# A change to a kernel

A Trainium2 kernel in raw Bass for eight cores. Each change is traced through the code before it is run; then its result is given, and at the end why.

## The inputs

From the reference program:

~~~python
D_MODEL = 1024
BATCH = 32
SEQ = 2048
DEPTH = 1
MIX_W = D_MODEL
POOL_W = (3 * D_MODEL) // 8
SSM_W = (3 * D_MODEL) // 8
ATT_W = D_MODEL - POOL_W - SSM_W
IN_W = 2 * MIX_W
POOL_WINDOWS = (2, 4, 8, 16)
POOL_GROUPS = len(POOL_WINDOWS)
POOL_GW = POOL_W // POOL_GROUPS
SSM_GROUP = 16
SSM_NG = SSM_W // SSM_GROUP
SSM_N = 64
DT_MIN = 1e-3
DT_MAX = 1e-1
N_MEM = 256
MEM_HEADS = 4
MEM_HD = ATT_W // MEM_HEADS
EPS = 1e-6
def setup_inputs(seed: int = 0) -> dict:
    key = jax.random.key(seed)
    ks = jax.random.split(key, 20)
    f32 = jnp.float32
    nrm = lambda k, shape, s: jax.random.normal(k, shape, f32) * s
    n_idx = jnp.arange(SSM_N, dtype=f32)
    a_re = -0.5 + nrm(ks[5], (DEPTH, SSM_NG, SSM_N), 1e-2)
    a_im = math.pi * n_idx[None, None, :] + nrm(ks[6], (DEPTH, SSM_NG, SSM_N), 1e-2)
    log_dt = jax.random.uniform(ks[7], (DEPTH, SSM_NG), f32, math.log(DT_MIN), math.log(DT_MAX))
    return {
        "x": nrm(ks[0], (BATCH, SEQ, D_MODEL), 1.0),
        "mem": nrm(ks[1], (BATCH, N_MEM, D_MODEL), 1.0),
        "g_pre": 1.0 + nrm(ks[2], (DEPTH, D_MODEL), 0.02),
        "w_in": nrm(ks[3], (DEPTH, D_MODEL, IN_W), D_MODEL ** -0.5),
        "w_pool": nrm(ks[4], (DEPTH, POOL_GROUPS, POOL_GW, POOL_GW), POOL_GW ** -0.5),
        "pool_scale": 1.0 + nrm(ks[8], (DEPTH, POOL_W), 0.02),
        "a_re": a_re,
        "a_im": a_im,
        "log_dt": log_dt,
        "b_re": nrm(ks[9], (DEPTH, SSM_NG, SSM_N, SSM_GROUP), (2 * SSM_GROUP) ** -0.5),
        "b_im": nrm(ks[10], (DEPTH, SSM_NG, SSM_N, SSM_GROUP), (2 * SSM_GROUP) ** -0.5),
        "c_re": nrm(ks[11], (DEPTH, SSM_NG, SSM_GROUP, SSM_N), (2 * SSM_N) ** -0.5),
        "c_im": nrm(ks[12], (DEPTH, SSM_NG, SSM_GROUP, SSM_N), (2 * SSM_N) ** -0.5),
        "d_skip": nrm(ks[13], (DEPTH, SSM_W), 1.0),
        "w_glu": nrm(ks[14], (DEPTH, SSM_W, 2 * SSM_W), SSM_W ** -0.5),
        "g_mem": 1.0 + nrm(ks[15], (DEPTH, D_MODEL), 0.02),
        "w_kv": nrm(ks[16], (DEPTH, D_MODEL, 2 * ATT_W), D_MODEL ** -0.5),
        "w_out": nrm(ks[17], (DEPTH, MIX_W, D_MODEL), MIX_W ** -0.5),
        "g_post": 1.0 + nrm(ks[18], (DEPTH, D_MODEL), 0.02),
    }
~~~

## The kernel

This version passes the check below. Parts that the changes do not touch are left out, as marked.

~~~python
import contextlib
import math
import numpy as np
import concourse.bass as bass
import concourse.mybir as mybir
from concourse.bass_utils import run_bass_kernel_spmd
F32 = mybir.dt.float32
BF16 = mybir.dt.bfloat16
AF = mybir.ActivationFunctionType
ALU = mybir.AluOpType
N_CORES = 8
D = 1024
SSM_W = 384
ATT_W = 256
WINDOWS = (2, 4, 8, 16)
N_MEM = 256
EPS = 1e-6
Q = 8
T = 1024
M = T // Q
GATES = (6, 0, 7, 1, 2, 3, 4, 5)
class Area:
    def __init__(self, base):
        self.base = base
        self.tensor = base.tensor
        self.off0 = base.offset
        self.pstep = base.ap[0][0]
        self.n = base.ap[-1][1]
    def v(self, dims=None, off=0, p0=0, np_=128):
        if dims is None:
            dims = [[1, self.n]]
        return bass.AP(self.tensor, self.off0 + p0 * self.pstep + off,
                       [[self.pstep, np_]] + [list(d) for d in dims])
class Sig:
    def __init__(self, nc, es, name, keys, unit=1):
        self.sem = es.enter_context(nc.semaphore(name))
        self.pos = {k: (i + 1) * unit for i, k in enumerate(keys)}
    def at(self, *key):
        return self.pos[key]
def build_nc(NB, L):
    nc = bass.Bass("TRN2", target_bir_lowering=False)
    NT = L // T
    tiles = [(b, i) for b in range(NB) for i in range(NT)]
    N = len(tiles)
    def din(name, shape):
        return nc.dram_tensor(name, list(shape), F32, kind="ExternalInput").ap()
# ... lines 47 to 64 left out
    out_d = nc.dram_tensor("out", [NB, L, D], F32, kind="ExternalOutput").ap()
    with contextlib.ExitStack() as es:
        def raw(name, n, dt):
            return es.enter_context(nc.sbuf_tensor(name, [128, n], dt))
        def sb(name, n, dt):
            return Area(raw(name, n, dt)[:])
# ... lines 71 to 78 left out
        rQ = sb("rQ", 12, F32)
        gpost = sb("gpost", 1024, F32)
        identb = sb("identb", 128, BF16)
        shift = sb("shift", 240, BF16)
# ... lines 83 to 96 left out
        PT = Area(PT_t[:].bitcast(BF16))
# ... lines 98 to 100 left out
        st_in = sb("st_in", 12, F32)
        st_out = sb("st_out", 8, F32)
        Hc = sb("Hc", 24, F32)
        late = raw("late", 11312, F32)
        lpos = [0]
        def carve(n, dt, reset=False):
            if reset:
                lpos[0] = 0
            w = n if dt == F32 else n // 2
            c0 = lpos[0]
            lpos[0] += w
            assert lpos[0] <= 11312, lpos[0]
            base = late[:, c0:c0 + w]
            return Area(base if dt == F32 else base.bitcast(dt))
        wo = carve(8 * 1024, BF16)
        xr = [carve(1024, F32) for _ in range(2)]
        t1f = carve(1024, F32)
        t1b = Area(t1f.base.bitcast(BF16))
        T1 = carve(2 * 4 * 129, F32)
        T2 = carve(516, F32)
        T3 = carve(516, F32)
        Hs = [carve(2 * 512, BF16) for _ in range(2)]
        SB = carve(1056, F32)
        SS = [Area(SA_t[:]), SB]
# ... lines 125 to 144 left out
        ps = es.enter_context(nc.psum_tensor("ps_all", [128, 4096], F32))
        tr = [Area(ps[:, 512 * k:512 * k + 512].bitcast(BF16)) for k in range(2)]
        pS = Area(ps[:, 0:1024])
        pA = Area(ps[:, 1024:2048])
        pB = Area(ps[:, 2048:3072])
        pX = Area(ps[:, 3072:4096])
        def sig(name, keys, unit=1):
            return Sig(nc, es, name, [k if isinstance(k, tuple) else (k,) for k in keys], unit)
# ... lines 153 to 159 left out
        U = range(4)
# ... lines 161 to 237 left out
        att_g = sig("att_gated", [(n, a) for n in tn for a in range(2)])
        omm = sig("out_matmul", [(n, k) for n in tn for k in range(8)])
        o_sq = sig("out_sq", [(n, k) for n in tn for k in range(8)])
        o_ms = sig("out_ms", [(n, k) for n in tn for k in range(8)])
        o_r = sig("out_rstd", [(n, k) for n in tn for k in range(8)])
        o_n = sig("out_normed", [(n, k) for n in tn for k in range(8)])
        o_add = sig("out_added", [(n, k) for n in tn for k in range(8)])
        xr_ld = [sig(f"xr{k}_ld", [(n, j) for n in tn for j in range(k, 8, 2)], 16) for k in range(2)]
        out_st = [sig(f"out{k}_st", [(n, j) for n in tn for j in range(k, 8, 2)], 16) for k in range(2)]
        def rows(d, n, j):
            b, i = tiles[n]
            return d[b, i * T:(i + 1) * T, :].rearrange("(m j) d -> j m d", j=Q)[j]
        def pool_rows(k):
            return ((0, 96 * k, 96), (96, 288 + 32 * k, 32))
        def sync_program(e):
            def load(buf, src, s, dims=None, off=0, np_=128):
                e.dma_start(out=buf.v(dims, off=off, np_=np_), in_=src).then_inc(s.sem, 16)
            def load_front(front):
                q = fpos[front]
                kind, n, j = front
                if q >= 3:
                    e.wait_ge(fr_h.sem, fr_h.at(*fronts[q - 3]))
                src = rows(x_d, n, j) if kind == "x" else mem_d[n, j * 128:(j + 1) * 128, :]
                e.dma_start(out=xn[q % 3].v(), in_=src).then_inc(x_ld[q % 3].sem, 16)
            def load_residual(n, j):
                s = out_st[j % 2]
                if j >= 2:
                    e.wait_ge(s.sem, s.at(n, j - 2))
                elif n > 0:
                    e.wait_ge(s.sem, s.at(n - 1, 6 + j))
                e.dma_start(out=xr[j % 2].v(), in_=rows(x_d, n, j)).then_inc(xr_ld[j % 2].sem, 16)
            def store(n, j):
                e.wait_ge(o_add.sem, o_add.at(n, j))
                e.dma_start(out=rows(out_d, n, j), in_=xr[j % 2].v()).then_inc(out_st[j % 2].sem, 16)
            for k in ("ldt", "are", "aim"):
                load(sm[k], sm_d[k], sm_ld)
# ... lines 274 to 278 left out
            load(ctab, ctab_d, small_ld)
            load(gpost, gpost_d.partition_broadcast(128), small_ld)
            load(wps, w_pool_d, misc_ld, np_=96)
            load(psc, pscale_d.partition_broadcast(96), misc_ld, np_=96)
# ... lines 283 to 315 left out
        def scalar_program(e):
            def load_w(p):
                hf, dc = divmod(p, 8)
                e.dma_start(out=stage[p % 4].v(), in_=w_in_d[dc * 128:(dc + 1) * 128, hf * 1024:(hf + 1) * 1024]
                            ).then_inc(w_ld[p % 4].sem, 16)
            def cast_w(p):
                hf, dc = divmod(p, 8)
                e.wait_ge(w_ld[p % 4].sem, w_ld[p % 4].at(p // 4))
                m = 640 if hf == 0 else 1024
                e.activation(out=wi.v([[1, m]], off=dc * 2048 + hf * 1024), in_=stage[p % 4].v([[1, m]]), func=AF.Copy,
                             scale=small.v([[1, 1]], off=dc)).then_inc(w_cast.sem, 1)
            def square(front):
# ... lines 328 to 336 left out
                elif q > 10 and fronts[q - 1][2] == 7:
                    e.wait_ge(o_add.sem, o_add.at(fronts[q - 1][1] - 1, 7))
                unused = yaT if q < 10 else t1b
                e.activation(out=unused.v([[1, 1024]]), in_=xn[q % 3].v(), func=AF.Square,
                             accum_out=st_in.v([[1, 1]], off=4 * (q % 3))).then_inc(fr_sq.sem, 1)
            def hT_copy(n, j):
                e.wait_ge(fr_t.sem, fr_t.at("x", n, j))
                e.activation(out=hT.v([[1024, 8], [1, 128]], off=j * 128), in_=tr[j % 2].v([[128, 8], [1, 128]]),
                             func=AF.Copy).then_inc(hT_cp.sem, 1)
            def glu_tanh(n, u):
                e.wait_ge(glu_mm.sem, glu_mm.at(n, u))
                if u > 0:
                    e.wait_ge(glu_m.sem, glu_m.at(n, u - 1))
                else:
                    e.wait_ge(rout.sem, rout.at(n, 2, 7))
                e.activation(out=T2.v([[1, 512]]), in_=pX.v([[1, 512]], off=512), func=AF.Tanh,
                             scale=0.5).then_inc(glu_t.sem, 1)
            def q_copy(n, a):
                e.wait_ge(qmm.sem, qmm.at(n, a))
                if n > 0 and a == 0:
                    e.wait_ge(pool_g.sem, pool_g.at(n - 1, 2))
                e.activation(out=qT.v([[1, 1024]], off=1024 * a), in_=(pB if a else pA).v(),
                             func=AF.Copy).then_inc(q_cp.sem, 1)
            def ug_copy(n, c):
                e.wait_ge(utr.sem, utr.at(n, c))
                if n > 0 and c == 0:
                    e.wait_ge(glu_mm.sem, glu_mm.at(n - 1, 5))
                e.activation(out=Ug[c].v(), in_=tr[c % 2].v(), func=AF.Copy).then_inc(ug_cp.sem, 1)
            def score_exp(n, u, mc):
                e.wait_ge(smm.sem, smm.at(n, u, mc))
                if u > 0 and mc == 0:
                    e.wait_ge(pvmm.sem, pvmm.at(n, u - 1))
                elif u == 0 and mc == 0 and n > 0:
                    e.wait_ge(att_g.sem, att_g.at(n - 1, 1))
                e.activation(out=PT.v([[1, 1024]], off=1024 * mc), in_=pS.v(), func=AF.Exp).then_inc(pexp.sem, 1)
            def den_inverse(n, u):
                e.wait_ge(pvmm.sem, pvmm.at(n, u))
                if u > 0:
                    e.wait_ge(ya.sem, ya.at(n, u - 1, 1))
                e.activation(out=ld.v(np_=64), in_=pX.v([[1, 512]], p0=64, np_=64), func=AF.Ln).then_inc(den.sem, 1)
                e.activation(out=ld.v(p0=64, np_=64), in_=pX.v([[1, 512]], off=512, np_=64),
                             func=AF.Ln).then_inc(den.sem, 1)
                e.wait_ge(den.sem, den.at(n, u, 1))
                e.activation(out=ld.v(), in_=ld.v(), func=AF.Exp, scale=-1.0).then_inc(den.sem, 1)
            def out_square(n, j):
                e.wait_ge(omm.sem, omm.at(n, j))
                if j >= 2:
                    e.wait_ge(o_n.sem, o_n.at(n, j - 2))
                if j > 0:
                    e.wait_ge(o_sq.sem, o_sq.at(n, j - 1))
                e.activation(out=hb[0].v(), in_=(pB if j % 2 else pA).v(), func=AF.Square,
                             accum_out=st_out.v([[1, 1]], off=4 * (j % 2))).then_inc(o_sq.sem, 1)
            def y_gelu(n, c):
                e.wait_ge(ymm.sem, ymm.at(n, c))
                if c == 0:
                    e.wait_ge(utr.sem, utr.at(n, 2))
                e.activation(out=Um.v([[16, 8], [384, 8], [1, 16]], off=c * 128),
                             in_=pX.v([[128, 8], [16, 8], [1, 16]]), func=AF.Gelu_apprx_tanh).then_inc(gelu.sem, 1)
            def yg_copy(n, c):
                e.wait_ge(ytr.sem, ytr.at(n, c))
                e.activation(out=Ug[c].v(), in_=tr[(c + 1) % 2].v(), func=AF.Copy).then_inc(yg_cp.sem, 1)
            def decay_rows(n, c):
                if c > 0:
                    e.wait_ge(rout.sem, rout.at(n, c - 1, 7))
                elif n > 0:
                    e.wait_ge(ssm_g.sem, ssm_g.at(n - 1, 5))
                e.activation(out=T3.v([[129, 4], [1, 128]], off=1), in_=rQ.v([[1, 4], [0, 128]], off=4 * c),
                             func=AF.Copy).then_inc(decay.sem, 1)
            def pool_copy(n, k):
                e.wait_ge(pmm.sem, pmm.at(n, k))
                if k == 0:
                    e.wait_ge(halo.sem, halo.at(n))
                e.activation(out=Up.v([[1, 1024]], off=k * 1056 + 32), in_=(pB if k == 1 else pA).v([[1, 128], [128, 8]]),
                             func=AF.Copy).then_inc(pool_cp.sem, 1)
            def gate_silu(n, k):
                c = GATES[k]
                e.wait_ge(gmm.sem, gmm.at(n, k))
                if c == 6:
                    e.wait_ge(pvmm.sem, pvmm.at(n, 3))
                elif c == 7:
                    e.wait_ge(att_g.sem, att_g.at(n, 0))
                out = attg.v() if c >= 6 else Gt.v([[1, 1024]], off=c * 1024)
                e.activation(out=out, in_=(pA if k % 2 else pB).v(), func=AF.Silu).then_inc(gate.sem, 1)
            def kT_copy(b):
                e.wait_ge(kvmm.sem, kvmm.at(b, 0))
                e.activation(out=kT.v(), in_=pX.v([[1, 512]]), func=AF.Copy, scale=0.125).then_inc(kT_cp.sem, 1)
            def square_ahead(n):
                q = fpos["x", n, 7] + 1 if n > 0 else 10
                for k in range(3):
                    square(fronts[q + k])
            for p in range(4):
                load_w(p)
# ... lines 429 to 443 left out
            def fold_copy(dc):
                e.wait_ge(fold_mm.sem, fold_mm.at(dc))
                for gi0, o, off, dims in ((0, 0, 0, [[96, 3], [1, 96]]), (3, 96, 288, [[32, 3], [1, 32]])):
                    e.activation(out=wi.v([[128, 3], [1, dims[1][1]]], off=dc * 2048 + 640 + o),
                                 in_=pX.v(dims, off=512 * (dc % 2) + off), func=AF.Copy,
                                 scale=small.v([[1, 1]], off=dc)).then_inc(fold_cp.sem, 1)
            for dc in range(8):
                cast_w(dc)
                e.wait_ge(foldT.sem, foldT.at(dc))
                if dc >= 2:
                    e.wait_ge(fold_mm.sem, fold_mm.at(dc - 2))
                e.activation(out=wT[dc % 2].v(np_=96), in_=pA.v([[1, 512]], off=512 * (dc % 2), np_=96),
                             func=AF.Copy).then_inc(foldT_cp.sem, 1)
                e.wait_ge(w_cast.sem, w_cast.at(dc))
# ... lines 458 to 577 left out
        def vector_program(e):
            cnt = [0]
            def tt(out, a, b, op, done=None):
                if cnt[0]:
                    e.wait_ge(vset.sem, cnt[0])
                if done is None:
                    e.tensor_tensor(out=out, in0=a, in1=b, op=op).then_inc(vset.sem, 1)
                    cnt[0] += 1
                else:
                    e.tensor_tensor(out=out, in0=a, in1=b, op=op).then_inc(done.sem, 1)
            def ts(out, a, s, op):
                if cnt[0]:
                    e.wait_ge(vset.sem, cnt[0])
                e.tensor_scalar(out=out, in0=a, scalar1=s, scalar2=None, op0=op).then_inc(vset.sem, 1)
                cnt[0] += 1
            def fill(out, val):
                e.memset(out, val).then_inc(vset.sem, 1)
                cnt[0] += 1
            def cp(out, a):
                if cnt[0]:
                    e.wait_ge(vset.sem, cnt[0])
                e.tensor_copy(out=out, in_=a).then_inc(vset.sem, 1)
                cnt[0] += 1
            t1, t2 = sm["t1"], sm["t2"]
            def cmul(outr, outi, ar_, ai_, br_, bi_, m1, m2):
                tt(m1, ar_, br_, ALU.mult)
                tt(m2, ai_, bi_, ALU.mult)
                tt(outr, m1, m2, ALU.subtract)
                tt(m1, ar_, bi_, ALU.mult)
                tt(m2, ai_, br_, ALU.mult)
                tt(outi, m1, m2, ALU.add)
            def csquare(cr, ci_):
                tt(t1.v(), cr.v(), cr.v(), ALU.mult)
                tt(t2.v(), ci_.v(), ci_.v(), ALU.mult)
                tt(ci_.v(), cr.v(), ci_.v(), ALU.mult)
                ts(ci_.v(), ci_.v(), 2.0, ALU.mult)
                tt(cr.v(), t1.v(), t2.v(), ALU.subtract)
            def h_scale(front):
                q = fpos[front]
                e.wait_ge(fr_r.sem, fr_r.at(*front))
                if q >= 2:
                    e.wait_ge(fr_t.sem, fr_t.at(*fronts[q - 2]))
                e.tensor_scalar(out=hb[q % 2].v(), in0=xn[q % 3].v(), scalar1=st_in.v([[1, 1]], off=4 * (q % 3) + 2),
                                scalar2=None, op0=ALU.mult).then_inc(fr_h.sem, 1)
            def u_copy(n, j):
                e.wait_ge(umm.sem, umm.at(n, j))
                e.tensor_copy(out=Um.v([[128, 24], [1, 16]], off=16 * j),
                              in_=pB.v([[16, 24], [1, 16]], off=512 * (j % 2))).then_inc(um_cp.sem, 1)
            def glu_mult(n, u):
                e.wait_ge(glu_t.sem, glu_t.at(n, u))
                if u > 0:
                    e.wait_ge(ssm_g.sem, ssm_g.at(n, u - 1))
                e.scalar_tensor_tensor(out=T3.v([[1, 512]]), in0=T2.v([[1, 512]]), scalar=1.0, in1=pX.v([[1, 512]]),
                                       op0=ALU.add, op1=ALU.mult).then_inc(glu_m.sem, 1)
            def carry_in(n, c):
                dst = T1.v([[516, 2], [129, 4], [1, 1]])
                if c > 0:
                    e.wait_ge(rout.sem, rout.at(n, c - 1, 7))
                elif n > 0:
                    e.wait_ge(rout.sem, rout.at(n - 1, 2, 7))
                    e.wait_ge(ssm_g.sem, ssm_g.at(n - 1, 5))
                else:
                    e.wait_ge(w3_cp.sem, w3_cp.at(1))
                    e.wait_ge(kmm.sem, kmm.at(2))
                e.memset(T3.v([[129, 4], [1, 1]]), 0.0).then_inc(car_in.sem, 1)
                if tiles[n][1] == 0:
                    e.memset(dst, 0.0).then_inc(car_in.sem, 1)
                else:
                    e.tensor_copy(out=dst, in_=Hc.v([[12, 2], [1, 4], [1, 1]], off=4 * c)).then_inc(car_in.sem, 1)
            def rotate_in(n, c):
                d = [[128, 4], [1, 128]]
                g = [[129, 4], [1, 128]]
                xre, xim = pX.v(d), pX.v(d, off=512)
                cs, sn = cosT.v(g, off=516 * c + 1), sinT.v(g, off=516 * c + 1)
                a, re, im = T2.v(d), T1.v(g, off=1), T1.v(g, off=517)
                e.wait_ge(xmm.sem, xmm.at(n, c))
                if c > 0:
                    e.wait_ge(rout.sem, rout.at(n, c - 1, 7))
                e.tensor_tensor(out=re, in0=xim, in1=sn, op=ALU.mult).then_inc(rin.sem, 1)
                e.tensor_tensor(out=a, in0=xre, in1=cs, op=ALU.mult).then_inc(rin.sem, 1)
                e.wait_ge(rin.sem, rin.at(n, c, 1))
                e.tensor_tensor(out=re, in0=a, in1=re, op=ALU.add).then_inc(rin.sem, 1)
                e.tensor_tensor(out=im, in0=xre, in1=sn, op=ALU.mult).then_inc(rin.sem, 1)
                e.wait_ge(rin.sem, rin.at(n, c, 2))
                e.tensor_tensor(out=a, in0=xim, in1=cs, op=ALU.mult).then_inc(rin.sem, 1)
                e.wait_ge(rin.sem, rin.at(n, c, 4))
                e.tensor_tensor(out=im, in0=a, in1=im, op=ALU.subtract).then_inc(rin.sem, 1)
            def scans(n, c):
                e.wait_ge(rin.sem, rin.at(n, c, 5))
                e.wait_ge(car_in.sem, car_in.at(n, c, 1))
                e.wait_ge(decay.sem, decay.at(n, c))
                for part in range(2):
                    g = T1.v([[1, 516]], off=516 * part)
                    e.tensor_tensor_scan(out=g, data0=T3.v(), data1=g, initial=0.0, op0=ALU.mult,
                                         op1=ALU.add).then_inc(scan.sem, 1)
            def rotate_out(n, c):
                gr, gi = T1.v([[1, 516]]), T1.v([[1, 516]], off=516)
                cs, sn = cosT.v([[1, 516]], off=516 * c), sinT.v([[1, 516]], off=516 * c)
                g = [[129, 4], [1, 128]]
                one = [[129, 4], [1, 1]]
                e.wait_ge(scan.sem, scan.at(n, c, 1))
                if c == 2:
                    e.wait_ge(ymm.sem, ymm.at(n, 0))
                for part, (p, q_, op) in enumerate(((cs, sn, ALU.subtract), (sn, cs, ALU.add))):
                    if part == 1:
                        e.wait_ge(rout.sem, rout.at(n, c, 3))
                    e.tensor_tensor(out=T2.v(), in0=gr, in1=p, op=ALU.mult).then_inc(rout.sem, 1)
                    e.tensor_tensor(out=T3.v(), in0=gi, in1=q_, op=ALU.mult).then_inc(rout.sem, 1)
                    e.wait_ge(rout.sem, rout.at(n, c, 4 * part + 1))
                    e.tensor_tensor(out=Hs[c % 2].v([[128, 4], [1, 128]], off=512 * part), in0=T2.v(g), in1=T3.v(g),
                                    op=op).then_inc(rout.sem, 1)
                    e.tensor_tensor(out=Hc.v([[1, 4], [1, 1]], off=12 * part + 4 * c), in0=T2.v(one, off=128),
                                    in1=T3.v(one, off=128), op=op).then_inc(rout.sem, 1)
            def out_norm(n, j):
                e.wait_ge(o_r.sem, o_r.at(n, j))
                if j > 0:
                    e.wait_ge(o_add.sem, o_add.at(n, j - 1))
                elif n > 0:
                    e.wait_ge(o_add.sem, o_add.at(n - 1, 7))
                e.scalar_tensor_tensor(out=t1f.v(), in0=(pB if j % 2 else pA).v(),
                                       scalar=st_out.v([[1, 1]], off=4 * (j % 2) + 2), in1=gpost.v(), op0=ALU.mult,
                                       op1=ALU.mult).then_inc(o_n.sem, 1)
            def att_scale(n, u):
                a, half = divmod(u, 2)
                e.wait_ge(den.sem, den.at(n, u, 2))
                if u == 0 and n > 0:
                    e.wait_ge(att_g.sem, att_g.at(n - 1, 1))
                for hh in range(2):
                    e.tensor_tensor(out=yaT.v([[1, 512]], off=1024 * a + 512 * half, p0=64 * hh, np_=64),
                                    in0=pX.v([[1, 512]], off=512 * hh, p0=64 * hh, np_=64),
                                    in1=ld.v(p0=64 * hh, np_=64), op=ALU.mult).then_inc(ya.sem, 1)
            def window_sum(n, k):
                e.wait_ge(pool_cp.sem, pool_cp.at(n, k))
                if k == 2:
                    e.wait_ge(pool_g.sem, pool_g.at(n, 0))
                elif n > 0:
                    e.wait_ge(pool_g.sem, pool_g.at(n - 1, 2))
                for h, (p0, np_, w) in enumerate(((0, 96, WINDOWS[k]), (96, 32, 16))):
                    e.tensor_tensor_scan(out=SS[k % 2].v([[1, 1040]], p0=p0, np_=np_),
                                         data0=Up.v([[1, 1040]], off=k * 1056 + 16, p0=p0, np_=np_),
                                         data1=Up.v([[1, 1040]], off=k * 1056 + 16 - w, p0=p0, np_=np_), initial=0.0,
                                         op0=ALU.add, op1=ALU.subtract).then_inc(wsum.sem, 1)
                e.wait_ge(wsum.sem, wsum.at(n, k, 1))
                S = SS[k % 2]
                if tiles[n][1] == 0:
                    e.tensor_tensor(out=S.v([[1, 16]], off=16), in0=S.v([[1, 16]], off=16),
                                    in1=ctab.v([[1, 16]], off=16 * k), op=ALU.mult).then_inc(wedge.sem, 1)
                    e.wait_ge(wedge.sem, wedge.at(tiles[n][0], k))
                e.scalar_tensor_tensor(out=S.v([[1, 1024]], off=16), in0=S.v([[1, 1024]], off=16),
                                       scalar=small.v([[1, 1]], off=16 + k), in1=Up.v([[1, 1024]], off=k * 1056 + 32),
                                       op0=ALU.mult, op1=ALU.subtract).then_inc(pdiff.sem, 1)
            def mem_copy(b):
                for j in range(2):
                    e.wait_ge(fr_t.sem, fr_t.at("m", b, j))
                    e.tensor_tensor(out=Um.v([[256, 8], [1, 128]], off=j * 128), in0=tr[j].v([[128, 8], [1, 128]]),
                                    in1=small.v([[1, 8], [0, 128]], off=8), op=ALU.mult).then_inc(memT_cp.sem, 1)
            def V_copy(b):
                e.wait_ge(kvmm.sem, kvmm.at(b, 1))
                for hh in range(2):
                    for mc in range(2):
                        e.tensor_copy(out=Vv.v([[512, 2], [1, 64]], off=(2 * hh + mc) * 128 + 64 * hh),
                                      in_=pX.v([[128, 2], [1, 64]], off=512 + 256 * mc + 64 * hh)).then_inc(V_cp.sem, 1)
            fill(sm["hp"].v([[1, 1]]), math.pi / 2)
            fill(small.v([[1, 1]], off=20), -0.5)
            F = 12
            one_, lam_r, lam_i = [[1, F]], Lr.v([[1, F]], off=F), Li.v([[1, F]], off=F)
# ... lines 744 to 766 left out
            def double_tables(m):
                w = min(m, 129 - m)
                prb, pib = pr.v([[1, 12], [0, w]]), pi_.v([[1, 12], [0, w]])
                c0, s0 = cosT.v([[129, 12], [1, w]]), sinT.v([[129, 12], [1, w]])
                c1, s1 = cosT.v([[129, 12], [1, w]], off=m), sinT.v([[129, 12], [1, w]], off=m)
                cmul(c1, s1, c0, s0, prb, pib, tA.v([[w, 12], [1, w]]), tB.v([[w, 12], [1, w]]))
                if m < 128:
                    csquare(pr, pi_)
            def powers(k):
                cmul(Lr.v(one_, off=k * F), Li.v(one_, off=k * F), Lr.v(one_, off=(k - 1) * F),
                     Li.v(one_, off=(k - 1) * F), lam_r, lam_i, t1.v(), t2.v())
# ... lines 778 to 787 left out
            lm1, dn, cr, ci_ = sm["ai"], sm["dt"], sm["cr"], sm["ci"]
            ts(lm1.v(), lam_r, -1.0, ALU.add)
            tt(t1.v(), sm["are"].v(), sm["are"].v(), ALU.mult)
            tt(t2.v(), sm["aim"].v(), sm["aim"].v(), ALU.mult)
            tt(dn.v(), t1.v(), t2.v(), ALU.add)
            e.wait_ge(vset.sem, cnt[0])
            e.reciprocal(out=dn.v(), in_=dn.v()).then_inc(vset.sem, 1)
            cnt[0] += 1
            tt(t1.v(), lm1.v(), sm["are"].v(), ALU.mult)
            tt(t2.v(), lam_i, sm["aim"].v(), ALU.mult)
            tt(cr.v(), t1.v(), t2.v(), ALU.add)
            tt(cr.v(), cr.v(), dn.v(), ALU.mult)
            tt(t1.v(), lam_i, sm["are"].v(), ALU.mult)
# ... lines 801 to 810 left out
            def w1_tables(half):
                o = 6 * half
                er, ei = Er.v([[1, 6], [12, 8], [0, 16]], off=o), Ei.v([[1, 6], [12, 8], [0, 16]], off=o)
                br = smb["bre"].v([[16, 6], [0, 8], [1, 16]], off=16 * o)
                bi = smb["bim"].v([[16, 6], [0, 8], [1, 16]], off=16 * o)
                d = [[128, 6], [16, 8], [1, 16]]
                cmul(Wr.v(d, off=128 * o), Wi.v(d, off=128 * o), er, ei, br, bi, tA.v(d), tB.v(d))
                e.wait_ge(vset.sem, cnt[0])
                e.nop().then_inc(wr_ready.sem, 1)
# ... lines 820 to 852 left out
            tt(Dg.v(d16, np_=16), identf.v([[0, 24], [1, 16]], np_=16), dsk.v([[1, 24], [0, 16]], np_=16), ALU.mult)
            e.wait_ge(vset.sem, cnt[0])
            for r in range(3):
                e.wait_ge(kmm.sem, kmm.at(r))
                e.tensor_tensor(out=Kb.v([[128, 8], [1, 16]], off=1024 * r, np_=16),
                                in0=pX.v([[128, 8], [1, 16]], np_=16), in1=Dg.v([[16, 8], [1, 16]], off=128 * r, np_=16),
                                op=ALU.add).then_inc(k_cp.sem, 1)
                e.tensor_copy(out=Kb.v([[128, 8], [1, 112]], off=1024 * r + 16, np_=16),
                              in_=pX.v([[128, 8], [1, 112]], off=16, np_=16)).then_inc(k_cp.sem, 1)
            window_sum(0, 0)
            e.wait_ge(k_cp.sem, k_cp.at(5))
            window_sum(0, 1)
            window_sum(0, 2)
            for c in range(3):
                carry_in(0, c)
                rotate_in(0, c)
                scans(0, c)
                rotate_out(0, c)
            for k in range(3):
                e.wait_ge(wo_ld.sem, wo_ld.at(7))
                e.tensor_scalar(out=wo.v([[1, 1024]], off=(3 + k) * 1024), in0=wo.v([[1, 1024]], off=(3 + k) * 1024),
                                scalar1=0.5, scalar2=None, op0=ALU.mult).then_inc(wo_scaled.sem, 1)
            def ahead(n):
                q = fpos["x", n, 7] + 1 if n > 0 else 10
                h_scale(fronts[q])
                h_scale(fronts[q + 1])
            if N > 1:
                ahead(0)
            for n in range(1, N):
                if tiles[n][1] == 0:
                    mem_copy(tiles[n][0])
                    h_scale(("x", n, 0))
                    h_scale(("x", n, 1))
                    V_copy(tiles[n][0])
                for j in range(8):
                    if j + 2 < 8:
                        h_scale(("x", n, j + 2))
                    if j >= 1:
                        u_copy(n, j - 1)
                        if j <= 6:
                            glu_mult(n - 1, j - 1)
                u_copy(n, 7)
                carry_in(n, 0)
                rotate_in(n, 0)
                out_norm(n - 1, 0)
                scans(n, 0)
                out_norm(n - 1, 1)
                att_scale(n, 0)
                rotate_out(n, 0)
                out_norm(n - 1, 2)
                out_norm(n - 1, 3)
                att_scale(n, 1)
                carry_in(n, 1)
                rotate_in(n, 1)
                out_norm(n - 1, 4)
                scans(n, 1)
                out_norm(n - 1, 5)
                att_scale(n, 2)
                rotate_out(n, 1)
                out_norm(n - 1, 6)
                att_scale(n, 3)
                out_norm(n - 1, 7)
                carry_in(n, 2)
                window_sum(n, 0)
                rotate_in(n, 2)
                scans(n, 2)
                window_sum(n, 1)
                rotate_out(n, 2)
                window_sum(n, 2)
                if n + 1 < N:
                    ahead(n)
            for u in range(6):
                glu_mult(N - 1, u)
            for j in range(8):
                out_norm(N - 1, j)
        def gpsimd_program(e):
            def front_rstd(front):
                q = fpos[front]
                o = 4 * (q % 3)
                e.wait_ge(fr_sq.sem, fr_sq.at(*front))
                e.tensor_scalar(out=st_in.v([[1, 1]], off=o + 1), in0=st_in.v([[1, 1]], off=o), scalar1=1.0 / D,
                                scalar2=EPS, op0=ALU.mult, op1=ALU.add).then_inc(fr_ms.sem, 1)
                e.wait_ge(fr_ms.sem, fr_ms.at(*front))
                e.tensor_tensor(out=st_in.v([[1, 1]], off=o + 2), in0=st_in.v([[1, 1]], off=o + 1),
                                in1=small.v([[1, 1]], off=20), op=ALU.pow).then_inc(fr_r.sem, 1)
            def ssm_gate(n, u):
                c, h = divmod(u, 2)
                e.wait_ge(glu_m.sem, glu_m.at(n, u))
                gv = Gt.v([[1, 512]], off=(3 + c) * 1024 + 512 * h)
                e.tensor_tensor(out=gv, in0=T3.v([[1, 512]]), in1=gv, op=ALU.mult).then_inc(ssm_g.sem, 1)
            def out_row(n, j):
                o = 4 * (j % 2)
                e.wait_ge(o_sq.sem, o_sq.at(n, j))
                e.tensor_scalar(out=st_out.v([[1, 1]], off=o + 1), in0=st_out.v([[1, 1]], off=o), scalar1=1.0 / D,
                                scalar2=EPS, op0=ALU.mult, op1=ALU.add).then_inc(o_ms.sem, 1)
                e.wait_ge(o_ms.sem, o_ms.at(n, j))
                e.tensor_tensor(out=st_out.v([[1, 1]], off=o + 2), in0=st_out.v([[1, 1]], off=o + 1),
                                in1=small.v([[1, 1]], off=20), op=ALU.pow).then_inc(o_r.sem, 1)
            def residual(n, j):
                e.wait_ge(o_n.sem, o_n.at(n, j))
                e.wait_ge(xr_ld[j % 2].sem, xr_ld[j % 2].at(n, j))
                e.tensor_tensor(out=xr[j % 2].v(), in0=xr[j % 2].v(), in1=t1f.v(), op=ALU.add).then_inc(o_add.sem, 1)
            def pool_gate(n, k):
                e.wait_ge(pdiff.sem, pdiff.at(n, k))
                e.wait_ge(gate.sem, gate.at(n, GATES.index(k)))
                gv = Gt.v([[128, 8], [1, 128]], off=k * 1024)
                e.tensor_tensor(out=gv, in0=SS[k % 2].v([[1, 8], [8, 128]], off=16), in1=gv,
                                op=ALU.mult).then_inc(pool_g.sem, 1)
            def att_gate(n, a):
                e.wait_ge(gate.sem, gate.at(n, GATES.index(6 + a)))
                e.wait_ge(ya.sem, ya.at(n, 3, 1))
                e.tensor_tensor(out=Gt.v([[1, 1024]], off=(6 + a) * 1024), in0=yaT.v([[1, 1024]], off=1024 * a),
                                in1=attg.v(), op=ALU.mult).then_inc(att_g.sem, 1)
            def halo_move(n):
                e.wait_ge(pdiff.sem, pdiff.at(n, 2))
                if tiles[n + 1][1] == 0:
                    e.memset(Up.v([[1056, 3], [1, 16]], off=16), 0.0).then_inc(halo.sem, 1)
                else:
                    e.tensor_copy(out=Up.v([[1056, 3], [1, 16]], off=16),
                                  in_=Up.v([[1056, 3], [1, 16]], off=1040)).then_inc(halo.sem, 1)
            e.memset(Vv.v(), 1.0).then_inc(Vones.sem, 1)
            e.memset(shift.v(), 0.0).then_inc(shift_set.sem, 1)
            for j in range(3):
                front_rstd(("x", 0, j))
            e.wait_ge(shift_set.sem, 1)
            e.tensor_copy(out=shift.v([[1, 16]], off=112, np_=16), in_=identf.v([[1, 16]], np_=16)).then_inc(
                shift_set.sem, 1)
            for dc in range(8):
                e.dma_start(out=wkv.v([[1, 512]], off=dc * 512), in_=w_kv_d[dc * 128:(dc + 1) * 128, :]).then_inc(
                    wkv_ld.sem, 16)
            for c in range(3):
                e.dma_start(out=wg.v([[1, 768]], off=c * 768), in_=w_glu_d[c * 128:(c + 1) * 128, :]).then_inc(
                    wg_ld.sem, 16)
            for j in range(3, 8):
                front_rstd(("x", 0, j))
            front_rstd(("m", 0, 0))
            front_rstd(("m", 0, 1))
            e.wait_ge(fold_cp.sem, fold_cp.at(15))
            e.memset(Up.v([[1056, 3], [1, 32]]), 0.0).then_inc(halo.sem, 1)
            def ahead(n):
                q = fpos["x", n, 7] + 1 if n > 0 else 10
                for k in range(3):
                    front_rstd(fronts[q + k])
            att_gate(0, 0)
            att_gate(0, 1)
            e.wait_ge(kmm.sem, kmm.at(2))
            e.wait_ge(w3_cp.sem, w3_cp.at(1))
            e.wait_ge(t_cp.sem, t_cp.at(2))
            for c in range(8):
                e.dma_start(out=wo.v([[1, 1024]], off=c * 1024), in_=w_out_d[c * 128:(c + 1) * 128, :]).then_inc(
                    wo_ld.sem, 16)
            for k in range(3):
                pool_gate(0, k)
            if N > 1:
                halo_move(0)
                ahead(0)
            for n in range(1, N):
                if tiles[n][1] == 0:
                    front_rstd(("x", n, 1))
                    front_rstd(("x", n, 2))
                for j in range(8):
                    if j + 3 < 8:
                        front_rstd(("x", n, j + 3))
                    if 1 <= j <= 6:
                        ssm_gate(n - 1, j - 1)
                for j in range(8):
                    out_row(n - 1, j)
                    residual(n - 1, j)
                att_gate(n, 0)
                pool_gate(n, 0)
                att_gate(n, 1)
                pool_gate(n, 1)
                if n + 1 < N:
                    ahead(n)
                pool_gate(n, 2)
                if n + 1 < N:
                    halo_move(n)
            for u in range(6):
                ssm_gate(N - 1, u)
            for j in range(8):
                out_row(N - 1, j)
                residual(N - 1, j)
        def tensor_program(e):
            def transposes(front):
                q = fpos[front]
                kind, n, j = front
                e.wait_ge(fr_h.sem, fr_h.at(*front))
                if kind == "x" and j >= 2:
                    e.wait_ge(hT_cp.sem, hT_cp.at(n, j - 2))
                elif kind == "m":
                    if n == 0:
                        e.wait_ge(ug_cp.sem, ug_cp.at(0, 2))
                    else:
                        e.wait_ge(yg_cp.sem, yg_cp.at(n * NT - 1, 2))
                elif n > 0 and tiles[n][1] == 0:
                    e.wait_ge(memT_cp.sem, memT_cp.at(tiles[n][0], j))
                elif n > 0:
                    e.wait_ge(yg_cp.sem, yg_cp.at(n - 1, 1 + j))
                for dc in range(8):
                    ins = e.transpose(tr[j % 2].v([[1, 128]], off=dc * 128), hb[q % 2].v([[1, 128]], off=dc * 128),
                                      identb.v())
                ins.then_inc(fr_t.sem, 1)
            def u_block(n, j):
                e.wait_ge(hT_cp.sem, hT_cp.at(n, j))
                if j >= 2:
                    e.wait_ge(um_cp.sem, um_cp.at(n, j - 2))
                elif n > 0:
                    e.wait_ge(gate.sem, gate.at(n - 1, 6))
                for dc in range(8):
                    ins = e.matmul(pB.v([[1, 384]], off=512 * (j % 2)), lhsT=hT.v([[1, 128]], off=dc * 1024 + j * 128),
                                   rhs=wi.v([[1, 384]], off=dc * 2048), start=dc == 0, stop=dc == 7)
                ins.then_inc(umm.sem, 1)
            def glu(n, u):
                c, h = divmod(u, 2)
                if u == 0:
                    e.wait_ge(yg_cp.sem, yg_cp.at(n, 2))
                    if n + 1 < N and tiles[n + 1][1] == 0:
                        e.wait_ge(kT_cp.sem, kT_cp.at(tiles[n + 1][0]))
                        e.wait_ge(V_cp.sem, V_cp.at(tiles[n + 1][0], 3))
                else:
                    e.wait_ge(glu_m.sem, glu_m.at(n, u - 1))
                for half, oc in ((0, c), (1, 3 + c)):
                    for ct in range(3):
                        ins = e.matmul(pX.v([[1, 512]], off=512 * half), lhsT=wg.v([[1, 128]], off=ct * 768 + oc * 128),
                                       rhs=Ug[ct].v([[1, 512]], off=512 * h), start=ct == 0, stop=ct == 2)
                ins.then_inc(glu_mm.sem, 1)
            def proj_half(bank, col, h):
                for dc in range(8):
                    ins = e.matmul(bank.v([[1, 512]], off=512 * h), lhsT=wi.v([[1, 128]], off=dc * 2048 + col),
                                   rhs=hT.v([[1, 512]], off=dc * 1024 + 512 * h), start=dc == 0, stop=dc == 7)
                return ins
            def q_chunk(n, a):
                if a == 0:
                    e.wait_ge(hT_cp.sem, hT_cp.at(n, 7))
                    if n > 0:
                        e.wait_ge(gate.sem, gate.at(n - 1, 7))
                else:
                    e.wait_ge(um_cp.sem, um_cp.at(n, 7))
                bank = pA if a == 0 else pB
                proj_half(bank, 384 + 128 * a, 0)
                proj_half(bank, 384 + 128 * a, 1).then_inc(qmm.sem, 1)
            def u_transpose(n, c):
                if c == 0:
                    e.wait_ge(um_cp.sem, um_cp.at(n, 7))
                    e.wait_ge(hT_cp.sem, hT_cp.at(n, 6))
                elif c == 1:
                    e.wait_ge(hT_cp.sem, hT_cp.at(n, 7))
                else:
                    e.wait_ge(ug_cp.sem, ug_cp.at(n, 0))
                for k in range(8):
                    ins = e.transpose(tr[c % 2].v([[1, 128]], off=k * 128),
                                      Um.v([[1, 128]], off=(8 * c + k) * 128), identb.v())
                ins.then_inc(utr.sem, 1)
# ... lines 1106 to 1152 left out
            def y_transpose(n, c):
                e.wait_ge(gelu.sem, gelu.at(n, c))
                if c < 2:
                    e.wait_ge(pexp.sem, pexp.at(n, 3, 1))
                    if n == 0:
                        e.wait_ge(t_cp.sem, t_cp.at(2))
                else:
                    e.wait_ge(yg_cp.sem, yg_cp.at(n, 0))
                for j in range(8):
                    ins = e.transpose(tr[(c + 1) % 2].v([[1, 128]], off=j * 128),
                                      Um.v([[1, 128]], off=j * 384 + c * 128), identb.v())
                ins.then_inc(ytr.sem, 1)
# ... lines 1165 to 1190 left out
                    e.wait_ge(ya.sem, ya.at(n, u - 1, 1))
                for hh in range(2):
                    for mc in range(2):
                        ins = e.matmul(pX.v([[1, 512]], off=512 * hh),
                                       lhsT=Vv.v([[1, 128]], off=((2 * a + hh) * 2 + mc) * 128),
                                       rhs=PT.v([[1, 512]], off=(mc * 2 + hh) * 512), start=mc == 0, stop=mc == 1)
                ins.then_inc(pvmm.sem, 1)
            def pool_chunk(n, k, h):
                if h == 0:
                    if k == 2:
                        e.wait_ge(pool_cp.sem, pool_cp.at(n, 0))
                    elif n > 0:
                        e.wait_ge(o_n.sem, o_n.at(n - 1, 6 + k))
                    else:
                        e.wait_ge(q_cp.sem, q_cp.at(n, k))
                        e.wait_ge(fold_cp.sem, fold_cp.at(15))
                ins = proj_half(pB if k == 1 else pA, 640 + 128 * k, h)
                if h == 1:
                    ins.then_inc(pmm.sem, 1)
            def gate_chunk(n, k):
                if k < 2:
                    e.wait_ge(pool_cp.sem, pool_cp.at(n, 1 + k))
                else:
                    e.wait_ge(gate.sem, gate.at(n, k - 2))
                if n == 0 and k == 0:
                    e.wait_ge(w_cast.sem, w_cast.at(15))
                bank = pB if k % 2 == 0 else pA
                proj_half(bank, 1024 + 128 * GATES[k], 0)
                proj_half(bank, 1024 + 128 * GATES[k], 1).then_inc(gmm.sem, 1)
            def out_half(n, j, h):
                if h == 0:
                    if j == 0:
                        e.wait_ge(ssm_g.sem, ssm_g.at(n, 5))
                        e.wait_ge(pool_g.sem, pool_g.at(n, 2))
                        e.wait_ge(att_g.sem, att_g.at(n, 1))
                        if n + 1 < N:
                            e.wait_ge(q_cp.sem, q_cp.at(n + 1, 0))
                        else:
                            e.wait_ge(gate.sem, gate.at(n, 7))
                    elif j == 1:
                        if n + 1 < N:
                            e.wait_ge(q_cp.sem, q_cp.at(n + 1, 1))
                    else:
                        e.wait_ge(o_n.sem, o_n.at(n, j - 2))
                bank = pA if j % 2 == 0 else pB
                for c in range(8):
                    ins = e.matmul(bank.v([[1, 512]], off=512 * h), lhsT=Gt.v([[1, 128]], off=c * 1024 + j * 128),
                                   rhs=wo.v([[1, 512]], off=c * 1024 + 512 * h), start=c == 0, stop=c == 7)
                if h == 1:
                    ins.then_inc(omm.sem, 1)
            def memory_kv(b):
                for j in range(2):
                    transposes(("m", b, j))
                e.wait_ge(memT_cp.sem, memT_cp.at(b, 1))
                if b == 0:
                    e.wait_ge(wkv_ld.sem, wkv_ld.at(7))
                    e.wait_ge(fold_cp.sem, fold_cp.at(15))
                else:
                    e.wait_ge(gelu.sem, gelu.at(b * NT - 1, 2))
                for a in range(2):
                    for dc in range(8):
                        ins = e.matmul(pX.v([[1, 256]], off=256 * a), lhsT=wkv.v([[1, 128]], off=dc * 512 + a * 128),
                                       rhs=Um.v([[1, 256]], off=dc * 256), start=dc == 0, stop=dc == 7)
                ins.then_inc(kvmm.sem, 1)
                for mc in range(2):
                    for dc in range(8):
                        ins = e.matmul(pX.v([[1, 256]], off=512 + 256 * mc),
                                       lhsT=Um.v([[1, 128]], off=dc * 256 + mc * 128),
                                       rhs=wkv.v([[1, 256]], off=dc * 512 + 256), start=dc == 0, stop=dc == 7)
                ins.then_inc(kvmm.sem, 1)
            def fold():
                e.wait_ge(misc_ld.sem, misc_ld.at(3))
                for dc in range(8):
                    e.wait_ge(w_ld[dc % 4].sem, w_ld[dc % 4].at(dc // 4))
                    if dc >= 2:
                        e.wait_ge(foldT_cp.sem, foldT_cp.at(dc - 2))
                    for gi in range(4):
                        ins = e.transpose(pA.v([[1, 128]], off=512 * (dc % 2) + 128 * gi, np_=96),
                                          stage[dc % 4].v([[1, 96]], off=640 + 96 * gi), identf.v())
                    ins.then_inc(foldT.sem, 1)
                    if dc > 0:
                        fold_matmul(dc - 1)
                fold_matmul(7)
            def fold_matmul(dc):
                e.wait_ge(foldT_cp.sem, foldT_cp.at(dc))
                if dc == 0:
                    e.wait_ge(wps_ready.sem, 1)
                if dc >= 2:
                    e.wait_ge(fold_cp.sem, fold_cp.at(2 * dc - 3))
                for gi in range(4):
                    ins = e.matmul(pX.v([[1, 96]], off=512 * (dc % 2) + 96 * gi),
                                   lhsT=wT[dc % 2].v([[1, 128]], off=128 * gi, np_=96),
                                   rhs=wps.v([[1, 96]], off=96 * gi, np_=96), start=True, stop=True)
                ins.then_inc(fold_mm.sem, 1)
# ... lines 1285 to 1438 left out
            def _(e):
                sync_program(e)
            @block.scalar
            def _(e):
                scalar_program(e)
            @block.vector
            def _(e):
                vector_program(e)
            @block.gpsimd
            def _(e):
                gpsimd_program(e)
            @block.tensor
            def _(e):
                tensor_program(e)
# ... lines 1453 to 1488 left out
_NC_CACHE = {}
def kernel(**inputs):
    x = np.asarray(inputs["x"], dtype=np.float32)
    mem = np.asarray(inputs["mem"], dtype=np.float32)
    B, L, _ = x.shape
    NB = B // N_CORES
# ... lines 1495 to 1508 left out
~~~

## The check

Each version is built for the chip and then run in the instruction-level simulator with its race detector on. The run must end, and the outputs must be finite and agree with the reference within bounds. A version can fail by a data race, a semaphore race, a deadlock, NaN or inf, wrong values, a read of memory that it has not written, or a refusal by the build. The simulator fills memory that was never written with NaN and refuses most reads of bytes that still belong to an earlier tile.

## Change 1, to the kernel above

~~~diff
--- before.py
+++ after.py
@@ -381,7 +381,7 @@
             def out_square(n, j):
                 e.wait_ge(omm.sem, omm.at(n, j))
                 if j >= 2:
-                    e.wait_ge(o_n.sem, o_n.at(n, j - 2))
+                    e.wait_ge(o_add.sem, o_add.at(n, j - 2))
                 if j > 0:
                     e.wait_ge(o_sq.sem, o_sq.at(n, j - 1))
                 e.activation(out=hb[0].v(), in_=(pB if j % 2 else pA).v(), func=AF.Square,
@@ -688,15 +688,20 @@
                                     op=op).then_inc(rout.sem, 1)
                     e.tensor_tensor(out=Hc.v([[1, 4], [1, 1]], off=12 * part + 4 * c), in0=T2.v(one, off=128),
                                     in1=T3.v(one, off=128), op=op).then_inc(rout.sem, 1)
-            def out_norm(n, j):
-                e.wait_ge(o_r.sem, o_r.at(n, j))
+            def out_scale(n, j):
+                e.wait_ge(omm.sem, omm.at(n, j))
                 if j > 0:
                     e.wait_ge(o_add.sem, o_add.at(n, j - 1))
                 elif n > 0:
                     e.wait_ge(o_add.sem, o_add.at(n - 1, 7))
-                e.scalar_tensor_tensor(out=t1f.v(), in0=(pB if j % 2 else pA).v(),
-                                       scalar=st_out.v([[1, 1]], off=4 * (j % 2) + 2), in1=gpost.v(), op0=ALU.mult,
-                                       op1=ALU.mult).then_inc(o_n.sem, 1)
+                e.tensor_tensor(out=t1f.v(), in0=(pB if j % 2 else pA).v(), in1=gpost.v(),
+                                op=ALU.mult).then_inc(o_n.sem, 1)
+            def out_add(n, j):
+                e.wait_ge(o_r.sem, o_r.at(n, j))
+                e.wait_ge(o_n.sem, o_n.at(n, j))
+                e.wait_ge(xr_ld[j % 2].sem, xr_ld[j % 2].at(n, j))
+                e.scalar_tensor_tensor(out=xr[j % 2].v(), in0=t1f.v(), scalar=st_out.v([[1, 1]], off=4 * (j % 2) + 2),
+                                       in1=xr[j % 2].v(), op0=ALU.mult, op1=ALU.add).then_inc(o_add.sem, 1)
             def att_scale(n, u):
                 a, half = divmod(u, 2)
                 e.wait_ge(den.sem, den.at(n, u, 2))
@@ -894,25 +899,33 @@
                 u_copy(n, 7)
                 carry_in(n, 0)
                 rotate_in(n, 0)
-                out_norm(n - 1, 0)
+                out_scale(n - 1, 0)
                 scans(n, 0)
-                out_norm(n - 1, 1)
+                out_add(n - 1, 0)
+                out_scale(n - 1, 1)
                 att_scale(n, 0)
+                out_add(n - 1, 1)
+                out_scale(n - 1, 2)
                 rotate_out(n, 0)
-                out_norm(n - 1, 2)
-                out_norm(n - 1, 3)
+                out_add(n - 1, 2)
+                out_scale(n - 1, 3)
                 att_scale(n, 1)
+                out_add(n - 1, 3)
                 carry_in(n, 1)
+                out_scale(n - 1, 4)
                 rotate_in(n, 1)
-                out_norm(n - 1, 4)
+                out_add(n - 1, 4)
+                out_scale(n - 1, 5)
                 scans(n, 1)
-                out_norm(n - 1, 5)
+                out_add(n - 1, 5)
                 att_scale(n, 2)
+                out_scale(n - 1, 6)
                 rotate_out(n, 1)
-                out_norm(n - 1, 6)
+                out_add(n - 1, 6)
                 att_scale(n, 3)
-                out_norm(n - 1, 7)
+                out_scale(n - 1, 7)
                 carry_in(n, 2)
+                out_add(n - 1, 7)
                 window_sum(n, 0)
                 rotate_in(n, 2)
                 scans(n, 2)
@@ -924,7 +937,8 @@
             for u in range(6):
                 glu_mult(N - 1, u)
             for j in range(8):
-                out_norm(N - 1, j)
+                out_scale(N - 1, j)
+                out_add(N - 1, j)
         def gpsimd_program(e):
             def front_rstd(front):
                 q = fpos[front]
@@ -948,10 +962,6 @@
                 e.wait_ge(o_ms.sem, o_ms.at(n, j))
                 e.tensor_tensor(out=st_out.v([[1, 1]], off=o + 2), in0=st_out.v([[1, 1]], off=o + 1),
                                 in1=small.v([[1, 1]], off=20), op=ALU.pow).then_inc(o_r.sem, 1)
-            def residual(n, j):
-                e.wait_ge(o_n.sem, o_n.at(n, j))
-                e.wait_ge(xr_ld[j % 2].sem, xr_ld[j % 2].at(n, j))
-                e.tensor_tensor(out=xr[j % 2].v(), in0=xr[j % 2].v(), in1=t1f.v(), op=ALU.add).then_inc(o_add.sem, 1)
             def pool_gate(n, k):
                 e.wait_ge(pdiff.sem, pdiff.at(n, k))
                 e.wait_ge(gate.sem, gate.at(n, GATES.index(k)))
@@ -1017,7 +1027,6 @@
                         ssm_gate(n - 1, j - 1)
                 for j in range(8):
                     out_row(n - 1, j)
-                    residual(n - 1, j)
                 att_gate(n, 0)
                 pool_gate(n, 0)
                 att_gate(n, 1)
@@ -1031,7 +1040,6 @@
                 ssm_gate(N - 1, u)
             for j in range(8):
                 out_row(N - 1, j)
-                residual(N - 1, j)
         def tensor_program(e):
             def transposes(front):
                 q = fpos[front]
@@ -1232,6 +1240,7 @@
                             e.wait_ge(q_cp.sem, q_cp.at(n + 1, 1))
                     else:
                         e.wait_ge(o_n.sem, o_n.at(n, j - 2))
+                        e.wait_ge(o_sq.sem, o_sq.at(n, j - 2))
                 bank = pA if j % 2 == 0 else pB
                 for c in range(8):
                     ins = e.matmul(bank.v([[1, 512]], off=512 * h), lhsT=Gt.v([[1, 128]], off=c * 1024 + j * 128),
~~~

### Trace

1. The diff in order, facts only.
- `out_square`: for j>=2 the wait on `o_n(n, j-2)` becomes `o_add(n, j-2)`. It reads pA/pB and writes hb[0] and st_out[4*(j%2)].
- `out_norm` is split. `out_scale` waits `omm(n,j)` and the earlier `o_add`, reads pA/pB, writes t1f, increments `o_n`. `out_add` waits `o_r`, `o_n`, `xr_ld`, reads t1f, st_out and xr, writes xr, increments `o_add`.
- The Vector loop is re-ordered around scans, rotations and att_scale; the tail calls both halves.
- gpsimd: `residual` and its two call sites go, and with them its waits on `o_n` and `xr_ld`.
- `out_half`: for j>=2 it gains `e.wait_ge(o_sq.sem, o_sq.at(n, j - 2))`.

2. Banks. Each bank is 512 fp32: pA is banks 2-3, pB is banks 4-5. Even j uses pA, odd j uses pB, in the matmul, the square and the scale alike.

3. st_out reuse. Could slot j%2 be overwritten while `out_add(j-2)` still reads offset +2? `out_square(j)` writes the slot only after `o_add(j-2)`. `out_row(j)` waits `o_sq(j)` before it writes +1 and +2, so it too follows `o_add(j-2)`. For j=0 and j=1 the previous tile's readers are `out_add(n-1, 6)` and `(n-1, 7)`; the matmul `out_half(n,0)` waits `pool_g(n,2)`. That follows `pdiff(n,2)` from Vector, issued after `out_add(n-1,7)`. On the Vector queue there are many waited instructions between, and `square`'s printed `o_add.at(fronts[q - 1][1] - 1, 7)` also stands on Scalar for the ahead squares. Scalar's order for the rest is left out, but the old read of this slot by `out_norm(7)` lay at the same place. No finding.

4. t1f. Trip j=0 of tile 0: `omm` only. Trip j=3: `o_add(2)` precedes the write, and `out_add(2)` is the last reader. Tile 1, j=0: `o_add(0,7)`. The DRAIN does not make same-engine read-after-write safe, as the Trainium skill's VectorE page states, and `out_add` waits `o_n(n,j)` before reading t1f, which closes that. The write after read is closed by the `o_add` wait.

5. xr. `out_add(j)` waits `xr_ld[j%2].at(n,j)`; `store` waits `o_add(n,j)`; `load_residual` waits the store at j-2. The increment has moved from gpsimd to Vector, one producer for each count, still 8 per tile in order j=0..7. The semaphore values keep their meaning.

6. Operand rules. `out_scale` has one PSUM input and fp32 gpost in SBUF. `out_add` is SBUF only, in place on the same address, with a [128,1] fp32 scalar. Nothing starts off quadrant 0. Legal.

7. Deadlock. `out_square(3)` now needs `o_add(1)`, which follows `att_scale(n,0)` on Vector, which needs `den(n,0,2)` from Scalar. `out_scale(n-1,2)` now precedes `rotate_out(n,0)`, `out_scale(4)` precedes `rotate_in(n,1)`, `out_scale(6)` precedes `rotate_out(n,1)`. The Scalar and Tensor call orders that decide these are left out, so no cycle is established. The tail is acyclic: scale(j) needs omm(j), which needs o_n(j-2) and o_sq(j-2); add(j) needs o_r(j), which needs o_sq(j), which needs o_add(j-2).

8. What did `o_n` mean to others? Before, `out_norm(j)` waited `o_r(j)`, gpsimd's `out_row(j)` waited `o_sq(j)`, so `o_n(j)` implied that both Scalar's square and Vector's multiply had finished with the bank. Now `out_scale(j)` waits `omm(n, j)` and `o_add(j-1)` only. `o_n(j)` implies `o_sq(j-1)`, but not `o_sq(j)`. Every wait on `o_n` that frees a bank must be checked.

9. First such wait: `out_half`, j>=2. It now holds `o_n(j-2)` and `o_sq(j-2)`. For j=2 pA is free of both readers, and j=7 has `o_sq(5)`. Closed by the added line.

10. Second such wait: `pool_chunk(n, k, 0)` for k<2 and n>0:
`e.wait_ge(o_n.sem, o_n.at(n - 1, 6 + k))`
then `proj_half(pB if k == 1 else pA, ...)` with start at dc 0. For n=1, k=0 it overwrites pA after `o_n(0,6)`, while `out_square(0,6)` reads pA and is only bounded by `omm(0,6)`, `o_add(0,4)` and `o_sq(0,5)`. For k=1 it overwrites pB after `o_n(0,7)`. That count gives `o_add(0,6)`, hence `o_sq(0,6)`, but not `o_sq(0,7)`. The diff adds no `o_sq` wait here.

11. Could another Tensor wait order it? Among the printed waits before are `out_half(7)`'s `o_n(5)` and `o_sq(5)`. A wait in the left-out Tensor loop, such as one on a Scalar increment issued after `out_square(7)`, might order it; none is printed. On the printed lines a Tensor write to pA or pB is unordered with Scalar's read of it. The sequence is met at n=1 and at every later tile, since N is 8 by 4 batches of 2 tiles.

12. A further place: `out_square(n,j)` and `out_scale(n,j)` both start on `omm(n,j)` and read the same two banks from Scalar and Vector, with nothing between them. The Trainium skill's PSUM page warns that two engines on one bank and quadrant collide, reads against reads included. The old chain o_sq, o_r, o_n kept them apart; the new one does not. This holds for all eight j of every tile, j=0 of the first included.

13. hb[0]. `out_square(7)` writes it; `ahead`'s `h_scale` follows `out_add(n-1,7)`, which waited `o_r(7)`. That edge survives.

14. Weighing. Steps 10 and 12 are both unordered PSUM accesses. Step 12 is met first in time, at the first output row; step 10 has a write in it and is a plain race under any detector. The deadlock question of step 7 stays open behind left-out lines and ranks lower. The forecast is a data race on pA/pB: the shared read between Scalar and Vector, or the pool matmul over the square's read.

Verdict before the run: it fails with a data race (chance of passing: 7 in 100).

### Result

The version failed with a data race.

~~~text
PsumBankConflict: PSUM bank conflict (core 0): DVE READ(ps_all) and the earlier Activation READ(ps_all) both use PSUM bank 2, partitions 0-31, and nothing orders them: the earlier instruction is Activation instruction #167 and engine DVE is only synchronized with Activation instructions through #164.
Prior Instruction I-832 : ACT Activation out=[dt.bfloat16@hb0_set:[[1024, 128], [1, 1024]], dt.float32@st_out_set:[[8, 128], [1, 1]]] in=[dt.float32@ps_all_set+1024:[[4096, 128], [1, 1024]], 0, 1, 0] func=ActivationFunctionType.Square  update:S[out_sq]++1
Current Instruction I-2954 : DVE TensorTensor out=[dt.float32@late_set+6144:[[11312, 128], [1, 1024]]] in=[dt.float32@ps_all_set+1024:[[4096, 128], [1, 1024]], dt.float32@gpost_set:[[1024, 128], [1, 1024]]] op=AluOpType.mult  update:S[out_normed]++1
~~~

## Trying a fix

Step 12 found this: Activation instruction #167 is the Square of `out_square`, reading bank 2, and DVE's `TensorTensor` is `out_scale`, ordered only through Activation #164. Waiting for `o_sq(n, j)` in `out_scale` separates them and makes `o_n` release both readers, which also closes step 10.

~~~diff
--- before.py
+++ after.py
@@ -690,5 +690,5 @@
                                     in1=T3.v(one, off=128), op=op).then_inc(rout.sem, 1)
             def out_scale(n, j):
-                e.wait_ge(omm.sem, omm.at(n, j))
+                e.wait_ge(o_sq.sem, o_sq.at(n, j))
                 if j > 0:
                     e.wait_ge(o_add.sem, o_add.at(n, j - 1))
~~~

`o_sq(n, j)` follows `omm(n, j)` and the square's read, so scale, later `out_half` and `pool_chunk` are ordered after it. No count or space changes. The remaining risk is a deadlock: `out_scale` 2, 4 and 6 now need their squares before the rotations that follow, and squares 3 and 5 need adds behind `att_scale`. The Scalar and Tensor orders that decide this are left out, so a pass is likely but not certain. Chance of passing: 62 in 100.

The patched version passed the check.

The run confirms that ordering `out_scale` behind `o_sq(n, j)` ends the reported conflict and that no deadlock arises in the simulator; the patched version was not run on a chip. The patch cures the fault. It gives up the overlap of the square with the multiply on one row, and keeps the split and the move of the add to Vector. The line `e.wait_ge(o_sq.sem, o_sq.at(n, j - 2))` in `out_half` is now redundant. No run tested step 10's pool matmul alone.

## Why change 1 failed

The deciding rule, from the message and from the Trainium skill's PSUM page, is that two engines must not share a bank and quadrant unordered, even for two reads. Before the change, `e.wait_ge(o_r.sem, o_r.at(n, j))` protected the multiply's read. A chip could be harmed where the two reads overlap in time: with overlapping streams, that page measured ScalarE-read against VectorE-read raising `PSUM_COLLISION` on 20 of 20 executes, with readers mostly getting wrong data.

The trace in hindsight. The forecast of a data race was right. Step 12 decided it. Step 14 left the pair open between that and the pool matmul; the message shows the shared read.

False: step 3, "lay at the same place". `out_norm(n - 1, 7)` stood before `carry_in(n, 2)`; `out_add(n - 1, 7)` stands after it.

Step 10's fault stands on the printed waits alone: the left-out Tensor order that step 11 names, or the left-out Scalar order through Vector's wait on `den` in `att_scale`, could still close it, and the message does not report it. The patched version lacks it, since there `o_n(n - 1, 6 + k)` implies the matching `o_sq`. Step 12's claim for all eight `j` of every tile is likewise not shown: inside the loop `out_scale` of `j` 2, 4, 6 and 7 stands behind an `att_scale` whose wait on `den` could order it after the square if the left-out Scalar order allowed. The message shows one pair, and one is enough.

Step 7 rested on left-out call orders; the patched version keeps the Vector order and ended in the simulator, so that order does not deadlock there.

To carry over. When a PSUM read loses its wait on a value computed from another engine's read of the same bank, check what now orders the two reads, and recheck every wait that used the old completion count to free the bank.
